# A change to a kernel

A Trainium2 kernel in Tile. Each change is traced through the code before it is run; then its result is given, and at the end why.

## The inputs

From the reference program:

~~~python
D_MODEL = 1024
BATCH = 1
SEQ = 128
DEPTH = 2
DEC_BATCH = 1
DEC_SEQ = 512
PAST_LEN = 128
GRID_W = 64
N_MIXERS = 2
N_FOURIER_LAYERS = (DEPTH + 1) // 2
N_NA_LAYERS = DEPTH // 2
N_HEADS = 16
HEAD_DIM = D_MODEL // N_HEADS
N_FOURIER_GROUPS = 8
FOURIER_GROUP_DIM = D_MODEL // N_FOURIER_GROUPS
WIN_ROWS_MAX = 8
WIN_COLS = 16
D_FF = 2816
N_MOD = 9
RMS_EPS = 1e-6
kernel_name = "hybrid_fnet_natten_macaron_step"
_drawn_inputs = setup_inputs
def setup_inputs(seed: int = 0) -> dict:
    key = jax.random.key(seed)
    ks = jax.random.split(key, 18)
    f32 = jnp.float32
    def nrm(k, shape, scale):
        return jax.random.normal(k, shape, f32) * scale
    return {
        "x_prompt": nrm(ks[0], (BATCH, SEQ, D_MODEL), 1.0),
        "x_sample": nrm(ks[1], (DEC_BATCH, DEC_SEQ, D_MODEL), 1.0),
        "cache_k": nrm(ks[2], (DEC_BATCH, N_NA_LAYERS, N_HEADS, PAST_LEN, HEAD_DIM), 1.0),
        "cache_v": nrm(ks[3], (DEC_BATCH, N_NA_LAYERS, N_HEADS, PAST_LEN, HEAD_DIM), 1.0),
        "c": nrm(ks[4], (DEC_BATCH, D_MODEL), 1.0),
        "c_ctx": nrm(ks[5], (D_MODEL,), 1.0),
        "w_mod": nrm(ks[6], (DEPTH, D_MODEL, N_MOD * D_MODEL), 0.5 * D_MODEL ** -0.5),
        "b_mod": nrm(ks[7], (DEPTH, N_MOD * D_MODEL), 0.01),
        "norm_pre": 1.0 + nrm(ks[8], (DEPTH, 3, D_MODEL), 0.02),
        "norm_post": 1.0 + nrm(ks[9], (DEPTH, 3, D_MODEL), 0.02),
        "ffn_w1": nrm(ks[10], (DEPTH, 2, D_MODEL, 2 * D_FF), D_MODEL ** -0.5),
        "ffn_w2": nrm(ks[11], (DEPTH, 2, D_FF, D_MODEL), D_FF ** -0.5),
        "four_w_in": nrm(ks[12], (N_FOURIER_LAYERS, D_MODEL, D_MODEL), D_MODEL ** -0.5),
        "four_w_out": nrm(ks[13], (N_FOURIER_LAYERS, D_MODEL, D_MODEL), D_MODEL ** -0.5),
        "na_w_qkv": nrm(ks[14], (N_NA_LAYERS, D_MODEL, 3 * D_MODEL), D_MODEL ** -0.5),
        "na_w_out": nrm(ks[15], (N_NA_LAYERS, D_MODEL, D_MODEL), D_MODEL ** -0.5),
        "na_rpb": nrm(ks[16], (N_NA_LAYERS, N_HEADS, 2 * WIN_ROWS_MAX - 1, 2 * WIN_COLS - 1), 0.02),
    }
def setup_inputs(seed=0):
    import zlib
    import numpy as np
    out = dict(_drawn_inputs(seed))
    spreads = {}
    factors = {'b_mod': 2.987, 'norm_post': 5.421, 'na_rpb': 8.0}
    for name, (base, spread) in spreads.items():
        noise = np.random.default_rng([zlib.crc32(name.encode()), seed]).standard_normal(out[name].shape)
        drawn = base * np.exp(spread * noise) if base else spread * noise
        out[name] = __import__('jax').numpy.asarray(drawn.astype(out[name].dtype))
    for name, factor in factors.items():
        out[name] = (out[name] * factor).astype(out[name].dtype)
    return out
~~~

## The kernel

This version passes the check below. Parts that the changes do not touch are left out, as marked.

~~~python
from contextlib import ExitStack
from functools import partial
import numpy as np
import concourse.bacc as bacc
import concourse.bass as bass
import concourse.tile as tile
from concourse import mybir
from concourse.bass_utils import run_bass_kernel_spmd
from concourse.masks import make_identity
F32 = mybir.dt.float32
F32R = mybir.dt.float32r
AF = mybir.ActivationFunctionType
ALU = mybir.AluOpType
PSUM = bass.MemoryType.PSUM
P = 128
D = 1024
NCH = D // P
LAT = 512
CTX = 128
TOK = LAT + CTX
HALF = TOK // 2
DEPTH = 2
DFF = 2816
NF = DFF // P
HEADS = 16
HD = 64
QUADS = 4
GRID_W = 64
ROWS = 8
WIN = 16
GROUP = 128
EPS = 1e-6
MASKED = -1e30
UNIT = 1024
NWU = 6
NRAW = 4
NBLK = 20
SLICES = ((0, 4), (4, 8), (8, 12), (12, 16), (16, 22))
FAST = range(4, NF)
LATE = (NF - 2, NF - 1)
BEHIND = (36, 12, 28, 32, 12, 8)
BANKS = {"main": 4, "score": 2, "turn": 1, "sum": 1}
TEMPS = {"square": (2, TOK), "total": (2, TOK), "rms": (2, 3 * P), "left": (4, 384), "right": (3, 384)}
SEGS = (
# ... lines 45 to 47 left out
SPAN = ((0, HALF), (HALF, TOK))
BOTH = ((0, 0), (1, 0), (0, 1), (1, 1))
BM = 896
KL = 640
QUERY_SEGS = (((0, HALF, 64),), ((HALF, 448, HALF + 64), (448, LAT, 0)))
KEY_SEGS = (((0, P, P), (P, HALF, 3 * P)), ((HALF, 384, HALF + 256), (384, LAT, 0)))
BLOCK_KEYS = (slice(0, 3), slice(3, 0, -1), slice(2, 5), slice(0, 5, 2))
BLOCK_BIAS = (slice(0, 5, 2), slice(3, 6), slice(4, 7), slice(3, 6))
TAKEN = (
# ... lines 57 to 61 left out
QKV_ORDER = [("q", 0), ("k", 0), ("q", 1), ("k", 1), ("v0", 1), ("v1", 1), ("v0", 0), ("v1", 0), ("v0", 1), ("v1", 1)]
# ... lines 63 to 66 left out
QKV = list(dict.fromkeys(QKV_ORDER))
def queries(pair, p0):
    return pair[0][:, p0 * LAT : (p0 + 1) * LAT]
class Hidden:
    def __init__(self, block, quads):
        self.new, self.quads, self.blocks = block, quads, {}
    def block(self, part, c, half):
        key = (part, c // 4, half) if self.quads else (part, c // 2)
        if key not in self.blocks:
            self.blocks[key] = self.new(F32R).rearrange("p (c t) -> p c t", c=4 if self.quads else 2)
        return self.blocks[key]
    def at(self, part, c, half, n=1):
        b = self.block(part, c, half)
        if self.quads:
            return b[:, c % 4 : c % 4 + n, :]
        lo, hi = SPAN[half]
        return b[:, c % 2 : c % 2 + n, lo:hi]
    def chunk(self, c, half):
        return self.at(0, c, half)[:, 0, :], self.at(1, c, half)[:, 0, :]
    def tokens(self, part, c, a, b):
        return self.block(part, c, 0)[:, c % 2, a:b]
class Kernel:
    def __init__(self, ctx, tc, io, subs=6):
        self.tc, self.nc, self.io, self.subs = tc, tc.nc, io, subs
        pool = lambda name, bufs, **k: ctx.enter_context(tc.tile_pool(name=name, bufs=bufs, **k))
        self.keep = pool("keep", 1)
        self.raw = pool("raw", NRAW)
        self.wts = pool("wts", NWU)
        self.blkp = pool("blk", NBLK)
        self.dram = pool("dram", 1, space=bass.MemoryType.DRAM)
        self.tmp = pool("tmp", 1)
        self.small = pool("small", 8)
        self.psum = pool("psum", 8, space=PSUM)
# ... lines 100 to 109 left out
        self.latest = None
# ... lines 111 to 113 left out
    def name(self, what):
        self.serial += 1
        return f"{what}_{self.serial}"
    def bank(self, kind="main"):
        return self.psum.tile([P, 512], F32, tag=kind, name=self.name(kind), bufs=BANKS[kind])
    def temp(self, kind):
        n, width = TEMPS[kind]
        return self.tmp.tile([P, width], F32, tag=kind, name=self.name(kind), bufs=n)
    def ring(self, dt):
        return self.blkp.tile([P, 2 * TOK], dt, tag="blk", name=self.name("ring"))
    def col(self, n):
        return self.small.tile([P, n], F32, tag=f"col{n}", name=self.name("col"))
    def raw_tile(self, src, width=UNIT):
        t = self.raw.tile([P, UNIT], F32, tag="raw", name=self.name("raw"))[:, :width]
        self.nc.sync.dma_start(out=t, in_=src)
        return t
    def unit(self, i, ahead=3):
        while self.sent <= min(i + ahead, len(self.units) - 1):
            self.split_done[self.sent] = self.send(*self.units[self.sent])
            self.sent += 1
        return self.split_done[i]
    def send(self, kind, src):
        nc, two, one = self.nc, slice(512, UNIT), slice(0, 512)
        at = slice(0, UNIT)
# ... lines 138 to 140 left out
        elif kind == "sums":
            up, gate = self.raw_tile(src), self.fast["gate"]
            raw = self.raw.tile([P, UNIT], F32, tag="raw", name=self.name("sums"))
# ... lines 144 to 157 left out
        else:
            hi, lo = (self.wts.tile([P, UNIT], F32R, tag=tag, name=self.name(tag))[:, :n] for tag in ("hi", "lo"))
# ... lines 160 to 166 left out
    def mix(self):
        raw = self.mixed.pop(0)
        hi, lo = (self.ring(F32R)[:, :UNIT] for _ in range(2))
        self.split(hi, lo, raw)
        return hi, lo
    def behind(self, n=1):
        for _ in range(n):
            if self.background:
                self.background.pop(0)()
    def split(self, hi, lo, src):
        a = self.nc.scalar.activation(hi, src, AF.Copy)
        return a, self.nc.vector.tensor_tensor(lo, src, hi.bitcast(F32), op=ALU.subtract)
    def behind_of(self, *instructions):
        stack = ExitStack()
        for i in instructions:
            stack.enter_context(self.tc.issue_after(i.ins))
        return stack
    def mm3(self, out, whi, wlo, xhi, xlo, start, stop, more=False):
        mm = partial(self.nc.tensor.matmul, skip_group_check=True) if more else self.nc.tensor.matmul
        mm(out, whi, xhi, start=start, stop=False)
        mm(out, whi, xlo, start=False, stop=False)
        self.latest = mm(out, wlo, xhi, start=False, stop=stop)
        self.tick(3 * 0.46 * max(256, out.free_size()))
    def tick(self, ns):
        self.now += ns
        for half in (0, 1):
            while self.side[half] and self.side[half][0] <= self.now:
                self.step(half)
        while self.woven and self.due <= self.now:
            self.due += self.pace
            self.woven.pop(0)()
    def step(self, half):
        due, gen = self.side[half]
        wait = next(gen, None)
        self.side[half] = None if wait is None else (max(due, 0) + wait, gen)
    def launch(self, half, gen, wait):
        assert self.side[half] is None
        self.normed[half] = [False, False]
        self.side[half] = (self.now + wait, gen)
    def finish(self, half):
        while self.side[half]:
            self.step(half)
    def proj(self, w, at, half, ktiles=NCH, kind="main"):
        ps = self.bank(kind)
        for k in range(ktiles):
            a = at(k)
            self.mm3(ps[:, :HALF], w[0][:, a : a + P], w[1][:, a : a + P], *self.h.chunk(k, half), k == 0, k == ktiles - 1)
        return ps
    def multi(self, ws, half):
        pss = [self.bank() for _ in ws]
        for k in range(NCH):
            a = k * P
            for w, ps in zip(ws, pss):
                self.mm3(ps[:, :HALF], w[0][:, a : a + P], w[1][:, a : a + P], *self.h.chunk(k, half),
                         k == 0, k == NCH - 1)
        return pss
    def setup(self):
        nc, io, keep = self.nc, self.io, self.keep
        self.y = keep.tile([P, NCH, TOK], F32, name="y")
        self.wide = keep.tile([P, 2, D], F32, name="wide")
        self.vec = keep.tile([P, DEPTH * 120], F32, name="vec")
        self.sk = keep.tile([P, NCH, 2], F32, name="sk")
        self.mod = keep.tile([P, DEPTH, 2, 72], F32, name="mod")
        self.coef = keep.tile([P, DEPTH, 3, 3, 2, NCH], F32, name="coef")
        self.ones = keep.tile([P, P], F32, name="ones")
        self.ident = keep.tile([P, P], F32, name="ident")
        self.mean = keep.tile([P, 1], F32, name="mean")
        self.power = keep.tile([P, 3], F32, name="power")
        self.junk = keep.tile([P, D], mybir.dt.bfloat16, name="junk")
# ... lines 236 to 245 left out
    def begin(self):
# ... lines 247 to 252 left out
        ps = self.bank("turn")
        sel = self.ident.rearrange("p (j r) -> p j r", j=4)[:, :, :2]
        for idx in (1, 0):
            out = ps[:, idx * 256 : (idx + 1) * 256]
            for k in range(NCH):
                raw = self.wts.tile([P, UNIT], F32, tag=("hi", "lo")[k % 2], name=self.name("first"))
# ... lines 259 to 266 left out
            with self.tc.high_priority():
                rows = self.temp("left")[:, :256]
                nc.scalar.activation(rows, out, AF.Copy)
                turned = self.bank("score")[:, :16]
                for a in range(2):
                    nc.tensor.matmul(turned[:, a * 8 : a * 8 + 8].rearrange("p (j c) -> p j c", j=4),
                                     rows[:, a * P : (a + 1) * P], sel, start=True, stop=True)
                for cond in range(2):
                    m = self.mod[:, 0, cond, idx * NCH : (idx + 1) * NCH].rearrange("p (j a) -> p j a", a=2)
                    nc.vector.tensor_copy(m, turned.rearrange("p (a j c) -> p c j a", a=2, j=4)[:, cond])
                    self.coefs(0, idx, (cond,))
            with self.tc.high_priority():
                next(chain, None)
        with self.tc.issue_after(load.ins), self.tc.issue_after(self.shifted.ins):
            self.unit(0, 3)
            for c in range(0, NCH, 2):
# ... lines 283 to 286 left out
    def first(self):
        nc, h = self.nc, self.hs[0]
        acc = None
        for c in range(0, NCH, 2):
            acc = self.sum_square(acc, self.xpair(0, c, 0))
        r = yield from self.inverse_rms(acc)
        for c in range(0, NCH, 2):
            nc.vector.tensor_tensor(self.pair(self.y, c, 0), self.xpair(0, c, 0),
                                    r[:, :HALF].unsqueeze(1).to_broadcast([P, 2, HALF]), op=ALU.mult)
        yield
        part = lambda c: (self.y[:, c, :HALF], self.coef[:, 0, 0, 0, 0, c : c + 1], self.coef[:, 0, 0, 1, 0, c : c + 1])
        for c in range(NCH):
            t, shift, scale = part(c)
            if c % 2:
                nc.vector.tensor_scalar(t, t, scale, None, op0=ALU.mult)
            else:
                nc.scalar.activation(t, t, AF.Copy, scale=scale)
        yield
        for c in range(NCH):
            t, shift, scale = part(c)
            hi, lo = h.chunk(c, 0)
            self.shifted = nc.scalar.activation(hi, t, AF.Identity, bias=shift)
            nc.vector.scalar_tensor_tensor(out=lo, in0=t, scalar=shift, in1=hi.bitcast(F32), op0=ALU.add,
                                           op1=ALU.subtract)
        self.later = [partial(nc.scalar.activation, t, t, AF.Identity, bias=shift)
                      for t, shift, scale in map(part, range(NCH))]
    def new_x(self, n):
        self.xs[n] = [self.ring(F32).rearrange("p (c t) -> p c t", c=2) for _ in range(NCH // 2)]
    def xpair(self, n, c, half):
        lo, hi = SPAN[half]
        return self.xs[n][c // 2][:, :, lo:hi]
    def bias_of(self, layer, idx):
        a = layer * 120 + idx * NCH
        return self.vec[:, a : a + NCH]
    def gain_of(self, layer, sub, post):
        a = layer * 120 + 72 + (24 if post else 0) + sub * NCH
        return self.vec[:, a : a + NCH]
    def gemv(self, raw, layer, j, conds=(0, 1)):
        for cond in conds:
            last = self.nc.vector.scalar_tensor_tensor(
                out=self.junk, in0=raw, scalar=1.0, in1=self.wide[:, cond, :],
                op0=ALU.mult, op1=ALU.mult, accum_out=self.mod[:, layer, cond, j : j + 1])
        return last
    def coefs(self, layer, idx, conds=(0, 1)):
        nc = self.nc
        sub, what = divmod(idx, 3)
        for cond in conds:
            m = self.mod[:, layer, cond, idx * NCH : (idx + 1) * NCH]
            c = self.coef[:, layer, sub, what, cond, :]
            if what == 0:
                nc.vector.tensor_tensor(c, m, self.bias_of(layer, idx), op=ALU.add)
                continue
            nc.vector.tensor_tensor(m, m, self.bias_of(layer, idx), op=ALU.add)
            if what == 1:
                nc.vector.scalar_tensor_tensor(out=c, in0=m, scalar=1.0, in1=self.gain_of(layer, sub, False),
                                               op0=ALU.add, op1=ALU.mult)
            else:
                nc.vector.scalar_tensor_tensor(out=c, in0=m, scalar=1.0 if sub == 1 else 0.5,
                                               in1=self.gain_of(layer, sub, True), op0=ALU.mult, op1=ALU.mult)
    def pair(self, tile, c, half, n=2):
        lo, hi = SPAN[half]
        return tile[:, c : c + n, lo:hi]
    def sum_square(self, acc, src):
        nc = self.nc
        if acc is None:
            acc = self.temp("total").rearrange("p (c t) -> p c t", c=2)
            nc.scalar.activation(acc, src, AF.Square)
            return acc
        sq = self.temp("square").rearrange("p (c t) -> p c t", c=2)
        self.squared = nc.scalar.activation(sq, src, AF.Square)
        nc.vector.tensor_tensor(acc, acc, sq, op=ALU.add)
        return acc
    def weigh(self, layer, sub, half, m, acc):
        if m % 2:
            acc = self.sum_square(acc, self.pair(self.y, m - 1, half))
            for i in (m - 1, m):
                for s, e, cond in SEGS[half]:
                    y = self.y[:, i, s:e]
                    self.nc.scalar.activation(y, y, AF.Copy, scale=self.coef[:, layer, sub, 2, cond, i : i + 1])
        return acc
    def weigh_last(self, layer, sub, half, m, acc, ps):
        nc = self.nc
        lo, hi = SPAN[half]
        sq = self.temp("square")[:, :HALF]
        with self.tc.high_priority():
            nc.scalar.activation(sq, ps[:, :HALF], AF.Square)
            for s, e, cond in SEGS[half]:
                nc.scalar.activation(self.y[:, m, s:e], ps[:, s - lo : e - lo], AF.Copy,
                                     scale=self.coef[:, layer, sub, 2, cond, m : m + 1])
        if m == NCH - 1:
            return acc + [sq]
        nc.vector.tensor_tensor(acc[:, 0], acc[:, 0], acc[:, 1], op=ALU.add)
        nc.vector.tensor_tensor(acc[:, 0], acc[:, 0], sq, op=ALU.add)
        return [acc[:, 0]]
    def inverse_rms(self, acc, root=2200, fold=1800):
        nc = self.nc
        final = type(acc) is list
        high = self.tc.high_priority
        if not final:
            with high():
                nc.vector.tensor_tensor(acc[:, 0], acc[:, 0], acc[:, 1], op=ALU.add)
            acc = [acc[:, 0]]
            yield fold
        in_turn = lambda: self.tc.issue_after(self.latest.ins) if self.latest else ExitStack()
        ps = self.bank("sum")
        cuts = (0, P, HALF - P)
        with in_turn():
            for j, t in enumerate(cuts):
                for i, part in enumerate(acc):
                    nc.tensor.matmul(ps[:, j : j + 1], part[:, t : t + P], self.mean, start=i == 0, stop=i == len(acc) - 1)
        col = self.col(3)
        with high():
            self.summed = nc.vector.tensor_scalar_add(col, ps[:, :3], EPS)
            nc.gpsimd.tensor_tensor(col, col, self.power, op=ALU.pow)
        yield root
        ps = self.bank("sum")
        with in_turn():
            for j, t in enumerate(cuts):
                self.spread = nc.tensor.matmul(ps[:, t : t + P], col[:, j : j + 1].to_broadcast([P, P]), self.ident,
                                               start=True, stop=True)
        r = self.temp("rms")[:, :HALF]
        with high():
            nc.scalar.activation(r, ps[:, :HALF], AF.Copy)
        if final:
            return r, ps
        yield 1300
        return r
    def pre(self, layer, sub, half, acc=None, fold=1800):
        nc = self.nc
        n = layer * 3 + sub
        h = self.hs[n]
        if acc is None:
            for c in range(0, NCH, 2):
                acc = self.sum_square(acc, self.xpair(n, c, half))
        r = yield from self.inverse_rms(acc, fold=fold)
        self.normed[half][1] = True
        rb = r[:, :HALF].unsqueeze(1)
        high = self.tc.high_priority
        for c in range(0, NCH, 2):
            with high() if c == 0 else ExitStack():
                t = self.pair(self.y, c, half)
                nc.vector.tensor_tensor(t, self.xpair(n, c, half), rb.to_broadcast([P, 2, HALF]), op=ALU.mult)
                for i in (c, c + 1):
                    for s, e, cond in SEGS[half]:
                        k = self.coef[:, layer, sub, :, cond, i : i + 1]
                        t = self.y[:, i, s:e]
                        if i % 2:
                            nc.vector.tensor_scalar(t, t, k[:, 1], k[:, 0], op0=ALU.mult, op1=ALU.add)
                        else:
                            nc.scalar.activation(t, t, AF.Identity, bias=k[:, 0], scale=k[:, 1])
                self.ready = self.split(h.at(0, c, half, 2), h.at(1, c, half, 2), self.pair(self.y, c, half))
            yield 2200
    def post(self, layer, sub, half, acc, last):
        nc = self.nc
        lo, hi = SPAN[half]
        r = yield from self.inverse_rms(acc, 2800 if half and sub != 1 else 2200)
        final = type(r) is tuple
        r, rp = r if final else (r, r)
        acc = None
        for c in range(0, NCH, 2):
            with self.tc.high_priority() if c == NCH - 2 else ExitStack():
                t = self.pair(self.y, c, half)
                engine, rb = (nc.gpsimd, r) if final and c == 2 else (nc.vector, rp)
                engine.tensor_tensor(t, t, rb[:, :HALF].unsqueeze(1).to_broadcast([P, 2, HALF]), op=ALU.mult)
                x = self.xpair(layer * 3 + sub + 1, c, half)
                engine.tensor_tensor(x, x, t, op=ALU.add)
                if last:
                    queue = nc.scalar if final and c == 2 else nc.sync
                    queue.dma_start(out=self.io["x_out"][:, c : c + 2, lo:hi], in_=x)
                else:
                    acc = self.sum_square(acc, x)
            yield 2500
        yield 1000
        self.normed[half][0] = True
        return acc
    def ffn(self, layer, which, base, boundary):
        nc = self.nc
        n = layer * 3 + 2 * which
        begun = [False, False]
        g, sums, kept, mixes = {}, {}, {}, {}
        quad = lambda t: t.rearrange("p (c t) -> p c t", c=4)
        def hidden(f, v, half):
            lo, hi = SPAN[half]
            self.split(g[f][:, 0, lo:hi], g[f][:, 1, lo:hi], v[:, :HALF])
        def w1(fs, half):
            for f in fs:
                if f not in g:
                    g[f] = self.ring(F32R).rearrange("p (a t) -> p a t", a=2)
            pss = []
            if len(fs) == 1 or n == half == 0:
                for f in fs:
                    for j in range(2):
                        w = self.unit(base + self.w1_at[f] + j)
                        with self.tc.issue_after(self.latest.ins):
                            pss.append(self.proj(w, lambda k: k * P, half, kind="score" if f == 2 else "main"))
            else:
                pss = self.multi([self.unit(base + self.w1_at[f] + j) for f in fs for j in range(2)], half)
            for i, f in enumerate(fs):
                gate, up = pss[2 * i], pss[2 * i + 1]
                s, v = self.temp("left"), self.temp("right")
                with self.tc.high_priority():
                    nc.scalar.activation(s[:, :HALF], gate[:, :HALF], AF.Silu)
                    nc.vector.tensor_tensor(v[:, :HALF], up[:, :HALF], s[:, :HALF], op=ALU.mult)
                    hidden(f, v, half)
                while self.later:
                    self.later.pop()()
        def part(i, k):
            return sums[i][0][:, k, :], sums[i][1][:, k, :]
        def combine(step):
            if step == 0:
                if n:
                    self.spilled = [self.dram.tile([P, 2 * TOK], F32, tag=f"spill{c}", name=self.name("spill"))
                                    for c in range(NCH // 2)]
                    for c in range(NCH // 2):
# ... lines 501 to 511 left out
            for i, to, a, b in steps:
                if k == 0:
                    sums[i] = [quad(self.ring(F32R)) for _ in range(2)]
                nc.vector.tensor_tensor(to, a, b, op=ALU.subtract)
                self.split(sums[i][0][:, k : k + 2, :], sums[i][1][:, k : k + 2, :], to)
        high, tt = self.tc.high_priority, nc.vector.tensor_tensor
        def product(f, ps, unit, at, x, start):
            w = mixes[f] if unit is None else self.unit(base + self.w1_at[f] + unit)
            for k in range(4):
                a = at + k * P
                self.mm3(ps, w[0][:, a : a + P], w[1][:, a : a + P], *x(k), start and k == 0, k == 3, not start)
        def w1_fast(f):
            g[f] = self.ring(F32R).rearrange("p (a t) -> p a t", a=2)
            late = f in LATE
            a, q = (self.temp("left")[:, :HALF] for _ in range(2))
            s, v = (self.temp("right")[:, :HALF] for _ in range(2))
            x, y, z = (self.bank(kind)[:, :HALF] for kind in ("main", "score", "main"))
            product(f, x, 0, 0, lambda k: self.h.chunk(k, 0), True)
            with high():
                nc.scalar.activation(a, x, AF.Copy)
            product(f, y, 1, 512, lambda k: part(2, k), True)
            with high():
                tt(q, y, a, op=ALU.subtract)
            product(f, z, 1, 0, lambda k: part(3, k), True)
            with high():
                tt(a, q, z, op=ALU.subtract)
            if not late:
                w = one(f, a, 2)
            product(f, x, 0, 512, lambda k: self.h.chunk(4 + k, 0), False)
            with high():
                nc.scalar.activation(s, x, AF.Silu)
            product(f, z, 2, 0 if late else 512, lambda k: part(4, k), False)
            with high():
                tt(v, q, z, op=ALU.subtract)
                tt(v, v, s, op=ALU.mult)
# ... lines 547 to 551 left out
        def one(f, a, unit):
            w = self.bank()[:, :HALF]
            product(f, w, unit, 0, lambda k: part(1, k), True)
            with high():
                tt(a, a, w, op=ALU.add)
            return w
        def two(f, a, q, w, unit, at):
            product(f, w, unit, at, lambda k: self.h.chunk(4 + k, 1), False)
            with high():
                nc.vector.scalar_tensor_tensor(out=q, in0=w, scalar=-1.0, in1=q, op0=ALU.mult, op1=ALU.subtract)
                nc.scalar.activation(q, q, AF.Silu)
                tt(a, a, q, op=ALU.mult)
                hidden(f, a, 1)
        def tail(f):
            a, q = kept[f]
            two(f, a, q, one(f, a, None), None, 512)
        acc = [None, None]
        seeded = {}
        def seed(s, half, m):
            lo, hi = SPAN[half]
            ps = seeded[s, half, m] = self.bank()
            with self.tc.high_priority():
                nc.scalar.activation(ps[:, :HALF], self.y[:, m, lo:hi], AF.Copy)
        def w2_part(ps, s, half, m, fs):
            f0, f1 = SLICES[s]
            lo, hi = SPAN[half]
            for f in fs:
                u, a = self.w2_tile(s, m, f - f0)
                w = self.unit(base + u)
                self.mm3(ps[:, :HALF], w[0][:, a : a + P], w[1][:, a : a + P],
                         g[f][:, 0, lo:hi], g[f][:, 1, lo:hi], f == f0 and s == 0, f == f1 - 1, s > 0)
        def w2(s, half, m):
            f0, f1 = SLICES[s]
            lo, hi = SPAN[half]
            fs = range(f0, f1)
            if f1 == NF and half == m == 0:
                for i in range(2):
                    w2_part(seeded[s, half, i], s, half, i, fs[:-1])
            ps = seeded.pop((s, half, m), None) or self.bank()
            w2_part(ps, s, half, m, fs[-1:] if f1 == NF and half == 0 and m < 2 else fs)
            if f1 == NF and half and n == self.subs - 1 and m >= NCH - 2:
                acc[half] = self.weigh_last(layer, 2 * which, half, m, acc[half], ps)
                return
            with self.tc.high_priority():
                nc.scalar.activation(self.y[:, m, lo:hi], ps[:, :HALF], AF.Copy)
            if f1 == NF:
                acc[half] = self.weigh(layer, 2 * which, half, m, acc[half])
        passed = done = 0
        adds = [(a[0], half, a[1]) for op, a, half in self.ffn_plan if op == "w2" and a[0]]
        for op, a, half in self.ffn_plan:
            if op == "w2" and a[0]:
                while adds and len(seeded) < 2 and adds[0][0] == a[0]:
                    seed(*adds.pop(0))
            if op == "w1":
                if not begun[half]:
                    self.finish(half)
                    begun[half] = True
                w1(a, half)
            elif op == "combine":
                combine(a)
            elif op == "fast":
                w1_fast(a)
            elif op == "mix":
                mixes[a] = self.mix()
            elif op == "tail":
                tail(a)
            elif op == "w2":
                w2(a[0], half, a[1])
                if a[0] < len(SLICES) - 1:
                    passed += 1
                    due = BEHIND[n] * passed // (2 * NCH * (len(SLICES) - 1))
                    self.behind(due - done)
                    done = due
# ... lines 625 to 631 left out
    def plan_ffn(self):
        plan = []
        for half in (0, 1):
            for i, fs in enumerate(((0, 1), (2,), (3,))):
                plan += [("w1", fs, half)]
                if half:
                    plan += [("combine", step, None) for step in ((), (0, 1), (2, 3))[i]]
# ... lines 639 to 647 left out
        for half in (0, 1):
# ... lines 649 to 654 left out
        for op, v, half in plan:
            if op == "fast":
                self.w1_at[v] = len(self.ffn_units)
                self.ffn_units += [("gate", v, 0), ("sums", v, 1)]
                self.ffn_units += [(kind, None, None) for kind in (("u2",) if v in LATE else ("up", "all"))]
            elif op == "w1":
                for f in v:
                    if f not in self.w1_at:
                        self.w1_at[f] = len(self.ffn_units)
                        self.ffn_units += [("w1", f, 0), ("w1", f, 1)]
            elif op == "w2" and v[0] not in self.w2_at:
                self.w2_at[v[0]] = len(self.ffn_units)
                f0, f1 = SLICES[v[0]]
                self.ffn_units += [("w2", f0, j) for j in range(f1 - f0)]
    def w2_tile(self, s, m, i):
        t = m * (SLICES[s][1] - SLICES[s][0]) + i
        return self.w2_at[s] + t // 8, t % 8 * P
    def list_units(self):
# ... lines 673 to 675 left out
        for i in range(DEPTH):
            for sub in range(3):
                self.bases.append(len(self.units))
                if sub != 1:
                    for op, v, j in self.ffn_units:
                        if op == "w2":
                            self.units.append(("plain", io["w2"][i, sub // 2, v + j]))
                        elif op == "w1":
                            self.units.append(("block" if v == 3 else "plain", io["w1"][i, sub // 2, v, j]))
                        else:
                            self.units.append((op, None if v is None else io["w1"][i, sub // 2, v, j]))
                    continue
                if i == 0:
# ... lines 689 to 691 left out
                else:
                    self.units += [("plain", io["qkv"][QKV.index(key)]) for key in QKV_ORDER]
                    self.square_units("na_out")
    def square_units(self, name):
        self.units += [("block" if m >= NWU else "plain", self.io[name][m]) for m in range(NCH)]
    def out_proj(self, layer, base, boundary, rest=None):
        nc = self.nc
        acc = [None, None]
        order = [(m, h) for h in (0, 1) for m in range(NCH)]
        early = {}
        if rest:
            for k in range(NCH):
                if k == NCH - 1:
                    rest()
                for m, half in order[:4]:
                    if k == 0:
                        early[m, half] = self.bank()
                    w, a = self.unit(base + m), k * P
                    self.mm3(early[m, half][:, :HALF], w[0][:, a : a + P], w[1][:, a : a + P],
                             *self.h.chunk(k, half), k == 0, k == NCH - 1)
        for m, half in order:
# ... lines 713 to 745 left out
        def zero(g0):
            ps = self.bank("sum")
            nc.tensor.matmul(ps[:, :8], cos, self.y[:, g0 : g0 + 4, 0 : LAT + 1 : LAT], start=True, stop=True)
            c = self.col(8)
            v = ps[:, :8].rearrange("p (g t) -> p g t", t=2)
            cc = c.rearrange("p (g t) -> p g t", t=2)
            nc.scalar.activation(cc[:, :, 0], v[:, :, 0], AF.Copy, scale=LAT ** -0.5)
            nc.scalar.activation(cc[:, :, 1], v[:, :, 1], AF.Copy, scale=CTX ** -0.5)
            for i in range(4):
                first[g0 + i] = (c[:, 2 * i : 2 * i + 1], c[:, 2 * i + 1 : 2 * i + 2])
        for half in (0, 1):
# ... lines 757 to 813 left out
    def weave(self, parts, ns):
        assert not self.woven
        self.woven = parts
        self.pace = ns / max(1, len(parts))
        self.due = self.now + self.pace
    def flush(self):
        while self.woven:
            self.woven.pop(0)()
    def attention(self, base, boundary):
        nc, io = self.nc, self.io
        self.cache = [self.ring(F32)[:, :D] for _ in range(2)]
        for i in range(2):
            nc.sync.dma_start(out=self.cache[i], in_=io["cache"][:, i])
        at = {key: base + n for n, key in enumerate(QKV_ORDER)}
        early = {key: base + QKV_ORDER.index(key) for key in QKV_ORDER}
        pairs, values, ctx_qk = {}, {}, {}
        def open_pair(c):
            pairs[c] = tuple(self.ring(F32R) for _ in range(3))
        sides = [(slice(64 * p0, 64 * p0 + 64), slice(64 - 64 * p0, 128 - 64 * p0)) for p0 in range(2)]
        def query(c, half, ps):
            qs = [queries(pairs[c], p0) for p0 in range(2)]
            base = SPAN[half][0]
            for lo, hi, to in QUERY_SEGS[half]:
                for p0, (rows, other) in enumerate(sides):
                    nc.scalar.activation(qs[p0][rows, to : to + hi - lo], ps[rows, lo - base : hi - base], AF.Copy,
                                         scale=HD ** -0.5)
            if half:
                ctx_qk[c] = self.temp("rms")
                for p0, (rows, other) in enumerate(sides):
                    q = ctx_qk[c][:, p0 * P : (p0 + 1) * P]
                    nc.gpsimd.memset(q[other], 0.0)
                    nc.scalar.activation(q[rows], ps[rows, LAT - HALF : HALF], AF.Copy, scale=HD ** -0.5)
            for lo, hi, to in QUERY_SEGS[half]:
                for p0, (rows, other) in enumerate(sides):
                    q = qs[p0][:, to : to + hi - lo]
                    nc.vector.scalar_tensor_tensor(out=q[other], in0=ps[rows, lo - base : hi - base], scalar=HD ** -0.5,
                                                   in1=q[rows].bitcast(F32), op0=ALU.mult, op1=ALU.subtract)
        def cached(c):
            for p0, (rows, other) in enumerate(sides):
                cache = self.cache[0][rows, c * P : (c + 1) * P]
                k = pairs[c][1 + p0][rows]
                nc.scalar.activation(k[:, 2 * P : 3 * P], cache, AF.Copy)
                nc.gpsimd.tensor_tensor(k[:, KL + 2 * P : KL + 3 * P], cache, k[:, 2 * P : 3 * P].bitcast(F32),
                                        op=ALU.subtract)
        def key(c, half, ps):
            ks = pairs[c][1:]
            base = SPAN[half][0]
            for lo, hi, to in KEY_SEGS[half]:
                for p0, (rows, other) in enumerate(sides):
                    nc.scalar.activation(ks[p0][rows, to : to + hi - lo], ps[rows, lo - base : hi - base], AF.Copy)
            for lo, hi, to in KEY_SEGS[half]:
                for p0, (rows, other) in enumerate(sides):
                    nc.vector.tensor_tensor(ks[p0][rows, KL + to : KL + to + hi - lo], ps[rows, lo - base : hi - base],
                                            ks[p0][rows, to : to + hi - lo].bitcast(F32), op=ALU.subtract)
# ... lines 868 to 871 left out
        def double(c):
            for p0, (rows, other) in enumerate(sides):
                k = pairs[c][1 + p0]
                nc.vector.tensor_copy(k[other], k[rows])
        def qk(c):
            open_pair(c)
            cached(c)
            for which, put in (("q", query), ("k", key)):
                for half in (0, 1):
                    ps = self.proj(self.unit(at[which, c]), lambda kk: kk * P, half)
                    with self.tc.high_priority():
                        put(c, half, ps)
            double(c)
        def v_out(quad, t, ps):
            for i, v in enumerate(values[quad]):
                nc.vector.tensor_copy(v[:, t, :], ps[:, i * P : (i + 1) * P])
                if t == 4:
                    nc.sync.dma_start(out=io["v_out"][2 * quad + i], in_=v[:, t, :])
        def v_tiles(quad, ts, at=at, bank="main"):
            if quad not in values:
                kind = ("total", "square")[quad % 2]
                values[quad] = [self.temp(kind).rearrange("p (t d) -> p t d", t=5) for _ in range(2)]
            w = [self.unit(at["v0", quad]), self.unit(at["v1", quad])]
            for t in ts:
                ps = self.bank(bank)
                for kk in range(NCH):
                    a = [self.h.tokens(part, kk, t * P, (t + 1) * P) for part in range(2)]
                    ww = w[kk // 4]
                    ws = slice((kk % 4) * 256, (kk % 4) * 256 + 256)
                    self.mm3(ps[:, :256], a[0], a[1], ww[0][:, ws], ww[1][:, ws], kk == 0, kk == NCH - 1)
                v_out(quad, t, ps)
        def products(jobs, half=None):
            todo = []
            for job in jobs:
                if job[0] == "v":
                    quad, t = job[1:]
                    todo.append((self.bank("score"), [self.unit(early["v0", quad]), self.unit(early["v1", quad])], t))
                else:
                    todo.append((self.bank(), self.unit(early[job]), None))
            for k in range(NCH):
                for ps, w, t in todo:
                    if t is None:
                        a = k * P
                        self.mm3(ps[:, :HALF], w[0][:, a : a + P], w[1][:, a : a + P], *self.h.chunk(k, half),
                                 k == 0, k == NCH - 1)
                    else:
                        a = [self.h.tokens(part, k, t * P, (t + 1) * P) for part in range(2)]
                        ws = slice((k % 4) * 256, (k % 4) * 256 + 256)
                        self.mm3(ps[:, :256], *a, w[k // 4][0][:, ws], w[k // 4][1][:, ws], k == 0, k == NCH - 1)
            def put(part=slice(None)):
                with self.tc.high_priority():
                    for job, (ps, w, t) in list(zip(jobs, todo))[part]:
                        if t is None:
                            {"q": query, "k": key}[job[0]](job[1], half, ps)
                        else:
                            v_out(job[1], t, ps)
            return put
        steps = self.attend(pairs, ctx_qk, values)
        period = lambda c: [part for step in steps[5 * c : 5 * c + 5] for part in step]
        qk_ns, v_ns = 4 * 8 * 3 * 147.0, 8 * 3 * 118.0
        self.finish(0)
        for c in (0, 1):
            open_pair(c)
        put = products([("q", 0), ("k", 0), ("q", 1), ("k", 1)], 0)
        for quad in (1, 0):
            while not self.normed[1][1 - quad]:
                self.step(1)
            if quad == 0:
                with self.behind_of(self.summed, self.squared):
                    put(slice(2))
            v_tiles(quad, (0, 1), early, "score")
        self.finish(1)
        with self.behind_of(*self.ready):
            for c in (0, 1):
                cached(c)
            put(slice(2, 4))
        products([("q", 0), ("k", 0), ("v", 0, 3), ("v", 0, 4)], 1)()
        double(0)
        v_tiles(0, (2,), early, "score")
        plan = {0: (1, (2, 3, 4)), 2: (2, (0, 1)), 3: (2, (2, 3, 4)), 4: (3, (0, 1)), 5: (3, (2, 3, 4))}
        for c in range(NCH - 1):
            quad, ts = plan.get(c, (0, ()))
            self.weave(period(c), (qk_ns if c else qk_ns / 2) + len(ts) * v_ns)
            if c in (3, 5):
                v_tiles(quad, ts)
            if c:
                qk(c + 1)
            else:
                for which, put in (("q", query), ("k", key)):
                    ps = self.proj(self.unit(early[which, 1]), lambda kk: kk * P, 1)
                    with self.tc.high_priority():
                        put(1, 1, ps)
                double(1)
            if ts and c not in (3, 5):
                v_tiles(quad, ts)
            self.flush()
        def parts_of(c):
            for half in (0, 1):
                self.split(self.h.at(0, c, half), self.h.at(1, c, half), self.pair(self.y, c, half, 1))
        for c in range(NCH - 2):
            parts_of(c)
        steps[5 * NCH - 4].append(partial(parts_of, NCH - 2))
        self.weave([part for step in steps[5 * NCH - 5 :] for part in step], 9000)
        def rest():
            self.flush()
            parts_of(NCH - 1)
        self.out_proj(1, base + len(QKV_ORDER), boundary, rest)
    def attend(self, pairs, ctx_qk, v):
        nc, io = self.nc, self.io
        state = {}
        def softmax(w, key, L, mx, src, sign):
            sm = self.col(1)
            nc.scalar.activation(L[:, :w], src, AF.Exp, bias=mx, scale=sign, accum_out=sm)
            nc.vector.reciprocal(sm, sm)
            state[key] = L, sm, w
        def scores(c, b, p0):
            if b == 0:
                state["bm", p0] = self.raw_tile(io["bias"][2 * c + p0], BM)
            tiles = lambda x: x.rearrange("p (c t) -> p c t", t=P)
            ps = self.bank("score")
            o = tiles(ps[:, :384])
            q = queries(pairs[c], p0)[:, b * P : (b + 1) * P]
            for part in range(2):
                k = tiles(pairs[c][1 + p0])[:, 5 * part : 5 * part + 5]
                nc.tensor.matmul(o, q, k[:, BLOCK_KEYS[b]], start=part == 0, stop=part == 1)
            L = self.temp("left")
            mx = self.col(1)
            nc.vector.tensor_tensor_reduce(out=tiles(L), in0=o, in1=tiles(state["bm", p0])[:, BLOCK_BIAS[b]],
                                           scale=-1.0, scalar=3e38, op0=ALU.add, op1=ALU.min, accum_out=mx)
            softmax(384, (c, b, p0), L, mx, L, -1.0)
        def ctx_scores(c, b, p0):
            ps = self.bank("score")
            qk = ctx_qk[c]
            nc.tensor.matmul(ps[:, :P], qk[:, p0 * P : (p0 + 1) * P], qk[:, 2 * P :], start=True, stop=True)
            L = self.temp("left")
            mx = self.col(1)
            nc.vector.tensor_reduce(out=mx, in_=ps[:, :P], axis=mybir.AxisListType.X, op=ALU.max)
            nc.vector.tensor_scalar_mul(mx, mx, -1.0)
            softmax(P, (c, b, p0), L, mx, ps[:, :P], 1.0)
        def scale(c, b):
            for p0 in range(2):
                L, sm, w = state[c, b, p0]
                nc.scalar.activation(L[:, :w], L[:, :w], AF.Copy, scale=sm)
        def turn(c, b, p0):
            L, sm, w = state.pop((c, b, p0))
            pt = self.bank("turn")
            for i in range(w // P):
                nc.tensor.transpose(pt[:, i * P : (i + 1) * P], L[:, i * P : (i + 1) * P], self.ident)
            ptb = self.temp("right")
            nc.scalar.activation(ptb[:, :w], pt[:, :w], AF.Copy)
            state["t", c, b, p0] = ptb
        def take(c, b):
            ptb = [state.pop(("t", c, b, p0)) for p0 in range(2)]
            cache_v = self.cache[1][:, c * P : (c + 1) * P]
            if b in (0, "c"):
                state["o"] = self.bank("sum")
            taken = ((0, 0, P, ((0, 4),)),) if b == "c" else TAKEN[b]
            for at, q0, nq, tiles in taken:
                for n, (i, k) in enumerate(tiles):
                    for p0 in range(2):
                        ds = slice(64 * p0, 64 * p0 + 64)
                        nc.tensor.matmul(state["o"][ds, q0 : q0 + nq],
                                         cache_v[:, ds] if k is None else v[c // 2][c % 2][:, k, ds],
                                         ptb[p0][:, i * P + at : i * P + at + nq], start=n == 0,
                                         stop=n == len(tiles) - 1)
            if b == 3:
                nc.vector.tensor_copy(self.y[:, c, :LAT], state["o"])
            if b == "c":
                nc.vector.tensor_copy(self.y[:, c, LAT:], state["o"][:, :P])
        blocks = [(c, b) for c in range(NCH) for b in (0, 1, 2, 3, "c")]
        steps = []
        for n in range(len(blocks) + 2):
            parts = []
            if 1 <= n <= len(blocks):
                parts.append(partial(scale, *blocks[n - 1]))
            if n < len(blocks):
                c, b = blocks[n]
                parts += [partial(ctx_scores if b == "c" else scores, c, b, p0) for p0 in range(2)]
            if n >= 2:
                parts.append(partial(take, *blocks[n - 2]))
            if 1 <= n <= len(blocks):
                parts += [partial(turn, *blocks[n - 1], p0) for p0 in range(2)]
            if n < 35 and n % 3 == 0:
                parts.append(self.behind)
            steps.append(parts)
        return steps
    def run(self):
# ... lines 1059 to 1062 left out
        for layer in range(DEPTH):
            for idx in range(9):
                if layer == 0 and idx < 2:
                    continue
                for f in range(NCH):
                    def job(layer=layer, idx=idx, f=f):
                        j = idx * NCH + f
                        self.gemv(self.raw_tile(self.io["w_mod_t"][layer, j]), layer, j)
                        if f == NCH - 1:
                            self.coefs(layer, idx)
                    self.background.append(job)
        for n in range(self.subs):
            layer, sub = divmod(n, 3)
            def chain(half, acc, n=n):
                last = n == self.subs - 1
                acc = yield from self.post(*divmod(n, 3), half, acc, last)
                if not last:
                    yield from self.pre(*divmod(n + 1, 3), half, acc)
            def boundary(half, acc, chain=chain):
                self.launch(half, chain(half, acc), 2000)
            self.h = self.hs[n]
            if sub == 1:
                self.xs[n + 1] = self.xs[n]
            if sub != 1:
                self.ffn(layer, sub // 2, self.bases[n], boundary)
            elif layer == 0:
                self.fourier(self.bases[n], boundary)
            else:
                self.attention(self.bases[n], boundary)
        assert self.subs < DEPTH * 3 or not self.background
        for half in (0, 1):
            self.finish(half)
# ... lines 1095 to 1137 left out
        for key0, tiles, col in (end, (0, (640, 384), 8 + qi // ROWS), (0, (640, 768), 8 + qi // ROWS)):
# ... lines 1139 to 1162 left out
OUTS = {"x_out": (P, NCH, TOK), "k_out": (NCH, P, CTX), "v_out": (NCH, CTX, P)}
def host_outputs(r):
    x = r["x_out"].transpose(1, 0, 2).reshape(D, TOK).T
    y_prompt = x[LAT:].reshape(1, CTX, D)
    y_sample = x[:LAT].reshape(GRID_W, ROWS, D).transpose(1, 0, 2).reshape(1, LAT, D)
    new_k = r["k_out"].reshape(HEADS, HD, CTX).transpose(0, 2, 1).reshape(1, 1, HEADS, CTX, HD)
    new_v = r["v_out"].reshape(NCH, CTX, 2, HD).transpose(0, 2, 1, 3).reshape(1, 1, HEADS, CTX, HD)
    return tuple(np.ascontiguousarray(a) for a in (y_prompt, y_sample, new_k, new_v))
def build(arrays, subs=6):
    nc = bacc.Bacc("TRN2", target_bir_lowering=False, num_devices=1, dynamic_dma_scratch_size=1024)
    io = {k: nc.dram_tensor(f"in_{k}", a.shape, mybir.dt.from_np(a.dtype), kind="ExternalInput").ap()
          for k, a in arrays.items()}
    for k, s in OUTS.items():
        io[k] = nc.dram_tensor(k, s, F32, kind="ExternalOutput").ap()
    with tile.TileContext(nc) as tc, ExitStack() as ctx:
        Kernel(ctx, tc, io, subs).run()
    return nc
def kernel(**inputs):
    arrays = host_inputs(**inputs)
    nc = build(arrays)
    r = run_bass_kernel_spmd(nc, [{f"in_{k}": a for k, a in arrays.items()}], core_ids=[0])
    return host_outputs(r.results[0])
~~~

## The check

Each version is built for the chip and then run in the instruction-level simulator with its race detector on. The run must end, and the outputs must be finite and agree with the reference within bounds. A version can fail by a data race, a semaphore race, a deadlock, NaN or inf, wrong values, a read of memory that it has not written, or a refusal by the build. The simulator fills memory that was never written with NaN and refuses most reads of bytes that still belong to an earlier tile. Tile gives a tile its slot at its first write; tiles of one tag take their slots in the order in which the code first writes them, while other ready work may be reordered; a deadlock over slots is found when the kernel is built.

## Change 1, to the kernel above

~~~diff
--- before.py
+++ after.py
@@ -391,9 +391,10 @@
         ps = self.bank("sum")
         cuts = (0, P, HALF - P)
         with in_turn():
-            for j, t in enumerate(cuts):
-                for i, part in enumerate(acc):
-                    nc.tensor.matmul(ps[:, j : j + 1], part[:, t : t + P], self.mean, start=i == 0, stop=i == len(acc) - 1)
+            for i, part in enumerate(acc):
+                for j, t in enumerate(cuts):
+                    nc.tensor.matmul(ps[:, j : j + 1], part[:, t : t + P], self.mean, start=i == j == 0 or len(acc) == 1,
+                                     stop=i == len(acc) - 1, skip_group_check=len(acc) > 1)
         col = self.col(3)
         with high():
             self.summed = nc.vector.tensor_scalar_add(col, ps[:, :3], EPS)
@@ -455,7 +456,7 @@
                     queue.dma_start(out=self.io["x_out"][:, c : c + 2, lo:hi], in_=x)
                 else:
                     acc = self.sum_square(acc, x)
-            yield 2500
+            yield 1800 if half and sub != 1 else 2500
         yield 1000
         self.normed[half][0] = True
         return acc
@@ -467,7 +468,7 @@
         quad = lambda t: t.rearrange("p (c t) -> p c t", c=4)
         def hidden(f, v, half):
             lo, hi = SPAN[half]
-            self.split(g[f][:, 0, lo:hi], g[f][:, 1, lo:hi], v[:, :HALF])
+            self.hid = self.split(g[f][:, 0, lo:hi], g[f][:, 1, lo:hi], v[:, :HALF])
         def w1(fs, half):
             for f in fs:
                 if f not in g:
@@ -585,8 +586,9 @@
             lo, hi = SPAN[half]
             fs = range(f0, f1)
             if f1 == NF and half == m == 0:
-                for i in range(2):
-                    w2_part(seeded[s, half, i], s, half, i, fs[:-1])
+                with self.behind_of(*self.hid):
+                    for i in range(2):
+                        w2_part(seeded[s, half, i], s, half, i, fs[:-1])
             ps = seeded.pop((s, half, m), None) or self.bank()
             w2_part(ps, s, half, m, fs[-1:] if f1 == NF and half == 0 and m < 2 else fs)
             if f1 == NF and half and n == self.subs - 1 and m >= NCH - 2:
@@ -945,7 +947,8 @@
             for c in (0, 1):
                 cached(c)
             put(slice(2, 4))
-        products([("q", 0), ("k", 0), ("v", 0, 3), ("v", 0, 4)], 1)()
+        with self.behind_of(self.latest):
+            products([("q", 0), ("k", 0), ("v", 0, 3), ("v", 0, 4)], 1)()
         double(0)
         v_tiles(0, (2,), early, "score")
         plan = {0: (1, (2, 3, 4)), 2: (2, (0, 1)), 3: (2, (2, 3, 4)), 4: (3, (0, 1)), 5: (3, (2, 3, 4))}
@@ -1014,7 +1017,8 @@
                 nc.scalar.activation(L[:, :w], L[:, :w], AF.Copy, scale=sm)
         def turn(c, b, p0):
             L, sm, w = state.pop((c, b, p0))
-            pt = self.bank("turn")
+            spare = p0 and blocks.index((c, b)) < 5 * NCH - 6
+            pt = self.bank("main" if spare else "turn")
             for i in range(w // P):
                 nc.tensor.transpose(pt[:, i * P : (i + 1) * P], L[:, i * P : (i + 1) * P], self.ident)
             ptb = self.temp("right")
~~~

### Trace

1. The hunks in order.
 - `inverse_rms`: loops swapped to part-outer, cut-inner. `start` becomes `i == j == 0 or len(acc) == 1`, and `skip_group_check` is set for two parts. Touches columns 0..2 of one "sum" bank.
 - `post`: the yield is 1800 instead of 2500 for `half and sub != 1`. Alters when half 1's chain is emitted.
 - `hidden`: stores the split's two instructions in `self.hid`.
 - `w2`: the early `w2_part` calls of the last slice go inside `behind_of(*self.hid)`.
 - `attention`: the half-1 `products(...)()` goes inside `behind_of(self.latest)`.
 - `turn`: for p0=1 and block index below 34 the bank tag is "main" (4 slots) instead of "turn" (1).

2. Statistic matmuls, one part. Every non-final call sets `acc = [acc[:, 0]]`, so `len(acc) == 1`: `start` is True and `stop` is True for each of the three cuts, and the check flag is False. The emitted sequence equals the old one.

3. Statistic matmuls, two parts. `weigh_last` returns `[acc[:, 0]]` at m=6 and `acc + [sq]` at m=7. The order is now (i0,j0) start; (i0,j1), (i0,j2) without start; then (i1,j0..2) without start. Are columns 1 and 2 stale at i=0? The Trainium skill's PSUM page says a start clears the bits of the whole 2 KiB bank on the quadrants written. The output spans 128 partitions, so all four quadrants clear. Columns 1 and 2 then find clear bits and overwrite, and i=1 adds on all three. No later start clears a partial sum.

4. Could (i0,j1) be issued before the starting (i0,j0)? Both need the same operands, `acc[:, 0]` and `self.mean`, and the same new bank. The first write in code order, which gives the tile its slot, is (i0,j0). `sq` may be ready before `acc[:, 0]`, but each i=1 matmul writes the column its i=0 matmul wrote and follows it. Nothing makes j1 ready sooner than j0, and the PSUM page has matmuls start and complete in program order. `ps[:, :3]` is read by VectorE after all six. This closes.

5. Shorter yield: does an earlier step of half 1 overfill a tag? In the chain each half holds at most one "rms" and one "total" tile. The `post` r is last used in its fourth trip, before `pre` obtains another, and the old sum is consumed before `post` starts a new one. Two halves hold two, against `TEMPS` of 2 each, at any interleaving. "square" tiles are written and added in one call. The "sum" bank is written and read between yields; the exception is the final `rp`, held over the yields of half 1 of n=5. No mm3 follows that boundary, and `run` finishes half 0 before half 1.

6. Earlier steps against attention. `v_tiles(1, ...)` takes both "square" tiles after `normed[1][0]`, and quad 0 takes both "total" tiles after `normed[1][1]`. The loop `while not self.normed[1][1 - quad]` still forces these if time has not reached them; reaching them sooner makes it a no-op. `pre` receives `acc`, so it writes no further square. `self.summed` and `self.squared` are then older instructions, still emitted earlier.

7. Ring order under the shorter yield. Half 1's chain starts only after `boundary`, when all accesses of sub-layer n to its g and hidden tiles have been emitted. The next ffn's `w1` for half 1 begins with `self.finish(half)`, so these blocks are first written before that point either way. Fourier's and `combine`'s details are left out (also `out_proj`, `send`, `plan_ffn`); no verdict rests on them.

8. `self.hid`: `split` returns a ScalarE and a VectorE instruction, and `behind_of` reads `.ins`, as it does for `self.ready`. A `hidden` call precedes any last-slice `w2`, because `w1` on f 0..3 runs `hidden`. Which instructions take the edge? The matmuls are on TensorE and take none. Splits sent by `unit()` on ScalarE or VectorE take one. Each edge points from later code to earlier code. Could the hidden split itself need one of those sends? Its operands come from products emitted before it, whose units were sent before those products. There is no cycle. `tick` inside the block could trace a chain step, but `finish` has drained both sides by then, and `boundary` for half 0 cannot come before slice 4.

9. `behind_of(self.latest)`: `latest` is the last mm3 of `v_tiles(0, (0, 1), early, "score")`. The block's matmuls get an order edge to it. The argument is evaluated once, before `products` reassigns `self.latest`. Both chains have finished (`self.finish(0)`, `self.finish(1)`), and the next `weave` asserts that nothing is woven. Score tiles of v 3 and 4 wait for the earlier `v_out` copies, already emitted. The main banks of q0 and k0 need slots that `put(slice(2))` freed earlier. The edge adds no backward wait.

10. `turn` in "main": is a held bank asked for by too many newcomers? Parts are woven inside `proj`, which holds one main bank over 8 mm3 of 3·0.46·320 = 441.6 ns, about 3533 ns. From `steps[2]` to `steps[39]` a step holds 6 or 7 parts with one p0=1 turn. For c=1 the tick pace exceeds 14112/33, about 428 ns, so about 8 parts fall in one `proj`: at most 2 spare turns. A `v_tiles` bank lasts 8·353 = 2826 ns, fewer still. Sequence A, T1, T2, then B: four slots suffice, and each T is copied out by `nc.scalar.activation(ptb...)` in the same part. After each period of the loop, `flush` emits remaining parts when no main bank is open. Period 6 has the same pace and the same count.

11. Last trips. `out_proj` opens four `early` main banks at k=0, filling all slots, while `steps[35:]` is woven. `steps[35]` turns block 34; 34 < 34 is False, so those use "turn". The last spare turn is block 33, in `steps[34]`, inside `period(6)`, flushed before `out_proj`. The boundary is exact.

12. Written bits left by transposes. A transpose covers 128 columns at a time and may leave other columns' bits clear in a main bank. Later seeds in ffn n=5 need bits set over 0..319. The `early` matmuls write `[:, :HALF]` with start at k=0 in all four main banks before that, setting columns 0..319. Within the turn, each 128-column block is overwritten and read whole. `pt[:, :w]` is at most 384 of 512 columns. `blocks` is assigned in `attend` before any part runs.

13. Forecast. No fault was found. The riskiest change is the transposes in "main" beside out_proj's four open banks; `blocks.index((c, b)) < 5 * NCH - 6` closes it, since it stops at block 33. What remains is the unseen fourier interleaving under the shorter yield. The version is expected to pass.

Verdict before the run: it passes the check (chance of passing: 88 in 100).

### Result

The version passed the check. It also gave the right result on a Trainium2 chip.

## Why change 1 passed

A near version deadlocked:

~~~text
DeadlockException: Deadlock detected!
Tile main_2886_19261 (needed by I-19262, InstMatmult from kernel.py::1021) is waiting for a slot of tag 'main' of pool 'psum' (bufs=4); all of that tag's slots are held by main_2858_19186, main_2862_19198, main_2876_19230, main_2882_19251.
Tile left_2902_19325 (needed by I-19327, InstCustomDveAnt from kernel.py::1001) is waiting for a slot of tag 'left' of pool 'tmp' (bufs=4); all of that tag's slots are held by left_2851_19116, left_2873_19224, left_2889_19273, left_2893_19285.
[cut]
~~~

From that version to this one:

~~~diff
--- before.py
+++ after.py
@@ -392,7 +392,8 @@
         cuts = (0, P, HALF - P)
         with in_turn():
-            for j, t in enumerate(cuts):
-                for i, part in enumerate(acc):
-                    nc.tensor.matmul(ps[:, j : j + 1], part[:, t : t + P], self.mean, start=i == 0, stop=i == len(acc) - 1)
+            for i, part in enumerate(acc):
+                for j, t in enumerate(cuts):
+                    nc.tensor.matmul(ps[:, j : j + 1], part[:, t : t + P], self.mean, start=i == j == 0 or len(acc) == 1,
+                                     stop=i == len(acc) - 1, skip_group_check=len(acc) > 1)
         col = self.col(3)
         with high():
@@ -1017,5 +1018,6 @@
         def turn(c, b, p0):
             L, sm, w = state.pop((c, b, p0))
-            pt = self.bank(("turn", "main")[p0])
+            spare = p0 and blocks.index((c, b)) < 5 * NCH - 6
+            pt = self.bank("main" if spare else "turn")
             for i in range(w // P):
                 nc.tensor.transpose(pt[:, i * P : (i + 1) * P], L[:, i * P : (i + 1) * P], self.ident)
~~~

The easiest place to break is the tail of attention, where `self.weave([part for step in steps[5 * NCH - 5 :] ...` runs inside `out_proj`. At k = 0 the loop over `order[:4]` takes `early[m, half] = self.bank()` four times. `BANKS` gives "main" 4 slots, and each of those banks gets its closing matmul only at k = 7, after `rest()` has flushed the woven parts. A fifth "main" tile first written in between can get no slot.

`spare = p0 and blocks.index((c, b)) < 5 * NCH - 6` prevents it. `steps[35]` turns block 34, and 34 < 34 is false, so every turn woven there uses "turn". The last spare turn is block 33, in `steps[34]`, inside `period(6)`, flushed before `out_proj`.

The near version had `self.bank(("turn", "main")[p0])` with no cutoff. Its message has main_2886_19261, needed by an InstMatmult at the transpose in `turn`, waiting while four "main" tiles hold every slot; they are likely the four early banks. The wait on "left" is likely a consequence: `scores` wants a tile while turns have yet to read theirs. The rule comes from the code's slot counts and the message. The kernel before the change kept all turns on "turn".

The trace in hindsight. The forecast was right. Step 11 decided it: four early banks, `steps[35]` turning block 34, the cutoff at 34. Step 10's counts stand: 441.6 ns per mm3, about 3533 ns per `proj`, 32 parts at 441 ns for c = 1, so at most two spare turns beside one open bank. One statement is false: step 5, "'square' tiles are written and added in one call". At m = 7 `weigh_last` returns `acc + [sq]`, and `inverse_rms` reads that tile in its matmuls, as step 3 had said. Step 7 rested on the left-out lines that call `boundary`. The pass settles step 13's doubt about fourier under the shorter yield, for this build and run.

To carry over. When a tile moves to another pool tag, list every place where its code can be woven in, and compare the tag's slots with the tiles held open there, the last woven block included.
